# A change to a kernel

A Trainium2 kernel in raw Bass. Each change is traced through the code before it is run; then its result is given, and at the end why.

## The inputs

From the reference program:

~~~python
D_MODEL = 1024
BATCH = 1
SEQ = 256
DEPTH = 1
N_MEM = 256
ATTN_HEADS = 8
HEAD_DIM = 64
D_ATTN = ATTN_HEADS * HEAD_DIM
D_CONV = D_MODEL - D_ATTN
CONV_WIDTH = 31
Q_BLOCK = 128
MEM_HEADS = 4
MEM_HEAD_DIM = D_MODEL // MEM_HEADS
N_GROUPS = 4
EXPERTS_PER_GROUP = 8
N_EXPERTS = N_GROUPS * EXPERTS_PER_GROUP
TOP_K_IN_GROUP = 2
D_EXPERT = D_MODEL // 2
EPS = 1e-6
OFF_Q = 0
OFF_K = OFF_Q + D_ATTN
OFF_V = OFF_K + D_ATTN
OFF_F = OFF_V + D_ATTN
OFF_C = OFF_F + ATTN_HEADS
D_IN = OFF_C + 2 * D_CONV
HG_HEADS = 8
HG_DK = 128
HG_DV = 128
HG_WIDTH = HG_HEADS * HG_DK
HG_VWIDTH = HG_HEADS * HG_DV
HG_CHUNK = 64
NSA_HEADS = 16
NSA_KV = 4
NSA_GROUP = NSA_HEADS // NSA_KV
NSA_DH = 64
NSA_WIDTH = NSA_HEADS * NSA_DH
NSA_KVW = NSA_KV * NSA_DH
CMP_LEN = 32
CMP_STRIDE = 16
CMP_HIDDEN = 256
SEL_BLOCK = 64
SEL_TOPK = 16
WINDOW = 512
Q_BLOCK_2 = 64
ROPE_THETA = 500000.0
ROPE_DIM = NSA_DH // 4
D_FF = 4 * D_MODEL
PLE_DIM = 256
NEG = -1e30
N_IN = int(sum(IN_SIZES))
def setup_inputs(seed=0):
    out = dict(first_inputs(seed))
    for name, value in second_inputs(seed + 1).items():
        if name != "x":
            out[name + "_2"] = value
    return out
def setup_inputs(seed=0):
    import zlib
    import numpy as np
    out = dict(_drawn_inputs(seed))
    spreads = {}
    factors = {'b_dw': 2.804,
     'conv_ln_b': 3.82,
     'norm_mem_g': 4.055,
     'mem_norm_g': 4.771,
     'b_route_group': 21.56,
     'b_route_expert': 36.922,
     'cmp_pe_k_2': 8.0,
     'b_glu': 2.862,
     'norm_ffn_g': 8.0}
    for name, (base, spread) in spreads.items():
        noise = np.random.default_rng([zlib.crc32(name.encode()), seed]).standard_normal(out[name].shape)
        drawn = base * np.exp(spread * noise) if base else spread * noise
        out[name] = jnp.asarray(drawn.astype(out[name].dtype))
    for name, factor in factors.items():
        out[name] = (out[name] * factor).astype(out[name].dtype)
    return out
~~~

## The kernel

This version passes the check below. Parts that the changes do not touch are left out, as marked.

~~~python
from contextlib import ExitStack
import numpy as np
import concourse.bass as bass
from concourse import mybir
F32 = mybir.dt.float32
F32R = mybir.dt.float32r
I32 = mybir.dt.int32
U32 = mybir.dt.uint32
BF16 = mybir.dt.bfloat16
ALU = mybir.AluOpType
ACT = mybir.ActivationFunctionType
AX = mybir.AxisListType
P = 128
T, D = 256, 1024
TT, KT = T // P, D // P
EPS = 1e-6
BIG = 1e30
HEADS, HEAD_DIM = 8, 64
# ... lines 19 to 21 left out
MEM_HEADS, MEM_DIM = 4, 256
# ... lines 23 to 33 left out
NSA_HEADS, NSA_KV, NSA_DH = 16, 4, 64
CMP_LEN, CMP_STRIDE = 32, 16
N_CMP = (T - CMP_LEN) // CMP_STRIDE + 1
CMP_HIDDEN = 256
ROPE_DIM, ROPE_THETA = 16, 500000.0
D_FF = 4 * D
BANKS = 8
SLOT = 4096
# ... lines 42 to 50 left out
def shape_constants():
    cols, parts = {}, []
# ... lines 53 to 63 left out
    half = ROPE_DIM // 2
    inv = (ROPE_THETA ** (-np.arange(half) * 2.0 / ROPE_DIM)).astype(np.float32)
# ... lines 66 to 74 left out
        same = p[:, None] // (2 * L) == p[None, :] // (2 * L)
# ... lines 76 to 83 left out
def unit_table():
    first = [(name, "w_in", 0, KT, start, 512) for name, start in
# ... lines 86 to 88 left out
    second = [(name, "w_in_2", 0, KT, start, 512) for name, start in zip(NAMES_2, IN_2)]
# ... lines 90 to 97 left out
def by_partition(w, k):
    return w.reshape(-1, k, P, w.shape[-1]).transpose(0, 2, 1, 3).reshape(-1, P, k * w.shape[-1])
def quad_pieces(w, k):
    n = w.shape[-1]
    tiles = w.reshape(QUADS, SIDE, -1, k, P, n).transpose(0, 2, 4, 1, 3, 5)
    return tiles.reshape(-1, P, SIDE * k * n)
def quad_column_pieces(w):
    tiles = w.reshape(QUADS, SIDE, 2, 2, P, 2, 512).transpose(0, 5, 2, 4, 1, 3, 6)
# ... lines 106 to 112 stand in the diff
    return np.ascontiguousarray(np.concatenate(parts))
def parameter_columns(inputs):
    return np.ascontiguousarray(np.concatenate([inputs[name].reshape(-1, P) for name, _ in PARAM_ROWS] + [inputs["w_dw"].reshape(-1, P)]).T)
NARROW = [("forget", HEADS), ("route", GROUPS + EXPERTS), ("gates", 3 * NSA_HEADS)]
def narrow_weights(inputs):
    f0 = 3 * D_ATTN
    experts = inputs["w_route_expert"][0].transpose(1, 0, 2).reshape(D, EXPERTS)
    parts = [inputs["w_in"][0][:, f0:f0 + HEADS],
# ... lines 121 to 123 left out
def two_blocks_kernel(nc, d, const_cols, out):
    ctx = ExitStack()
    with ctx:
        sb = lambda name, shape, dt=F32: ctx.enter_context(nc.sbuf_tensor(name, shape, dt))
# ... lines 128 to 135 left out
        small = sb("small", [P, 512])
# ... lines 137 to 143 left out
        ps = ctx.enter_context(nc.psum_tensor("ps", [P, BANKS, 512], F32))
        sems = {}
        def sem(name):
            if name not in sems:
                sems[name] = ctx.enter_context(nc.semaphore(name))
            return sems[name]
        for b in range(BANKS):
            sem(f"bank_filled{b}"), sem(f"bank_drained{b}")
        def page(i, start=0, size=PAGE):
            if i < 12:
                return arena[:, i * PAGE + start:i * PAGE + start + size]
            at = 3 * SLOT + (i - 12) * PAGE
            return ring[:, at + start:at + start + size]
        def parts(i):
            return parts_of_page[12 + i if i < 12 else i - 6][:, :]
        def grid(flat, a):
            return flat.rearrange("p (a b) -> p a b", a=a)
# ... lines 161 to 163 left out
        ident = const("ident")
        param_col, at = {}, 0
# ... lines 166 to 206 left out
        scores_diag, scores_cross = page(8), page(9, 0, 1024)
        factor_diag, factor_row = page(9, 0, 256), page(9, 1664, 256)
# ... lines 209 to 215 stand in the diff
        y_a = grid(page(8), TT)
# ... lines 217 to 223 stand in the diff
        cmp_wk2 = CMP[:, 1024:1280].rearrange("p (c u n) -> p c u n", c=2, u=2)
        cmp_wv2 = CMP[:, 1280:1408].rearrange("p (c n) -> p c n", c=2)
# ... lines 226 to 232 stand in the diff
        pT = grid(page(8, 512, 512), TT)
        ple = grid(page(9), TT)
# ... lines 235 to 241 left out
        o_rest = parts(1).rearrange("p (t k q) -> p k t q", t=TT, k=KT)
        proj_high, proj_rest = [grid(parts(n), KT) for n in (17, 1)]
        x_high, x_rest = [grid(parts(n), KT) for n in (9, 10)]
# ... lines 245 to 251 stand in the diff
            n = dict(NARROW)[name]
            return d["narrow"][:, at:at + KT * n].rearrange("p (k n) -> p k n", k=KT)
# ... lines 254 to 256 left out
        for name, _, _, k, _, n in first_units + second_units:
# ... lines 258 to 286 left out
        pair_stages = {"out": ["out0", "out1"], "mem_o": ["mem_o0", "mem_o1"],
                       "branch_a": ["branch_a0", "branch_a1"], "branch_b": ["branch_b0", "branch_b1"],
                       "out2": ["out2_0", "out2_1"], "ple_gate": ["ple_gate0", "ple_gate1"]}
# ... lines 290 to 297 stand in the diff
        merged_high, merged_rest = [grid(parts(n), KT) for n in (14, 15)]
        last_high, last_rest = [grid(parts(n), KT) for n in (5, 16)]
# ... lines 300 to 305 left out
        for n, (name, _, slot, _, _) in enumerate(units):
# ... lines 307 to 315 left out
        def slot_view(slot, k, n):
            flat = spare[:, 0:k * n] if slot == 6 else ring[:, slot * SLOT:slot * SLOT + k * n]
            return flat.rearrange("p (k n) -> p k n", k=k)
        def expert_halves(tag, m):
            if lies_apart(tag, m):
                return [page(n) for n in place_of(tag, m)[1][1]]
            flat = expert_flat(tag, m)
# ... lines 323 to 341 left out
            return max(m for m in range(PIECES * QUADS) if place_of("moe", m)[1] == place)
# ... lines 343 to 348 stand in the diff
            return ps[:, n % BANKS, :]
        def drained_by(eng, *names):
            for name in names:
                n = fills[name]
                eng.wait_ge(sem(f"bank_drained{n % BANKS}"), n // BANKS + 1)
        blocks1 = [dict(name=f"fa{t}", t=t, nk=P * (t + 1), n=t, scale=HEAD_DIM ** -0.5, heads=HEAD_OF,
                        p=page(9 + t, 0, HEADS * P * (t + 1)).rearrange("p (h k) -> p h k", h=HEADS),
                        pt=(page(9, 1024, 1024) if t == 0 else page(1)).rearrange("p (n q) -> p n q", q=P),
                        q=lambda h, t=t: qT1[64 * (h % 2):64 * (h % 2) + 64, h // 2, t * P:t * P + P],
# ... lines 358 to 366 stand in the diff
                        p=page((6, 7, 17)[n % 3], 0, HEADS * P * (t + 1)).rearrange("p (h k) -> p h k", h=HEADS),
# ... lines 368 to 375 stand in the diff
        def column_half(name, c):
# ... lines 377 to 381 left out
        half_of = lambda t: slice(t * P, t * P + P)
        pair_count = {stage: 4 * n for n, stage in enumerate(pair_stages)}
        turned_count = {"catT": 0, "crossO": 2, "mix2T": 6, "y_aT": 10, "y_bT": 14, "mergedT": 18, "pleT": 22}
# ... lines 385 to 395 left out
        def block_stats(blk):
            return [stat(64 + 24 * blk["n"] + 8 * j, 8) for j in range(3)]
# ... lines 398 to 417 stand in the diff
                    return slot_view(slot, k, n)
# ... lines 419 to 491 left out
                def turn_half(tag, src, t):
                    for f in range(2):
                        bank = open_bank(f"{tag}{t}{f}")
                        for j in range(4):
                            k = 4 * f + j
                            mm = nc.tensor.transpose(bank[:, j * P:j * P + P], src[:, t, k * P:k * P + P], ident)
                        close_bank(mm, f"{tag}{t}{f}")
                def half_turned(tag, t):
                    drained_by(pe, f"{tag}{t}0", f"{tag}{t}1")
# ... lines 501 to 514 left out
                def split_tokens(stage, c, t, before_part):
                    name = pair_stages[stage][c]
                    if (t, c) in before_part:
                        before_part[t, c]()
                    bank = open_bank(f"{name}{t}")
                    for k in range(KT):
                        if (t, c, k) in before_part:
                            before_part[t, c, k]()
                        h, j = k // 4, k % 4
                        if t == 0 and j == 0:
                            pe.wait_ge(sem("pair_rest_ready"), pair_count[stage] + 2 * c + h + 1)
                            if c == 0 and stage in pair_x_ready:
                                pair_x_ready[stage](h)
                        w, w_rest = pair_high[stage][2 * c + h], rest_half(name, h)
                        high, rest = pair_x[stage](k, t)
                        for n, (a, b) in enumerate(((high, w), (high, w_rest), (rest, w))):
                            mm = nc.tensor.matmul(bank, a, b[:, j, :], start=k + n == 0, stop=k == KT - 1 and n == 2)
                    close_bank(mm, f"{name}{t}")
                    unit_last_fill[name] = f"{name}{t}"
                def split_token_pair(stage, before_part):
                    for t in range(TT):
                        for c in range(2):
                            split_tokens(stage, c, t, before_part)
# ... lines 538 to 563 left out
                def scores(blk, beside=None):
                    nk = blk["nk"]
# ... lines 566 to 587 left out
                def turn_probs(blk):
                    pe.wait_ge(sem("probs_ready"), blk["n"] + 1)
                    tiles = HEADS * blk["nk"] // P
                    flat = blk["p"].rearrange("p h (j k) -> p (h j) k", k=P)
                    for f in range(tiles // 4):
                        name = f"{blk['name']}T{f}"
                        bank = open_bank(name)
                        for j in range(4):
                            mm = nc.tensor.transpose(bank[:, j * P:j * P + P], flat[:, 4 * f + j, :], ident)
                        close_bank(mm, name)
                def weigh_values(blk):
                    nj = blk["nk"] // P
                    drained_by(pe, *[f"{blk['name']}T{f}" for f in range(HEADS * nj // 4)])
                    bank = open_bank(f"{blk['name']}O")
                    for n, h in enumerate(blk["heads"]):
                        for j in range(nj):
# ... lines 604 to 609 stand in the diff
                idle_products(10)
                for t in range(TT):
# ... lines 612 to 638 left out
                drained_by(pe, "q0", "q1", "k0", "k1", "v0", "v1")
# ... lines 640 to 739 left out
                nc.tensor.matmul(bank[:, 0:32], const("earlier"), chosen[:, 1, :], start=False, stop=False)
# ... lines 741 to 835 left out
                def more_experts():
                    s, gather, product, turn_hidden, turn_spread, down, scatter = expert_steps("more")
                    with pe.Fori(0, MORE) as n:
# ... lines 839 to 842 left out
                        turn_hidden(n)
                        turn_spread(n)
# ... lines 845 to 851 stand in the diff
                pe.wait_ge(sem("busiest_ready"), 1)
                count = pe.value_load(busiest[0:1, 0:1], min_val=0, max_val=T)
# ... lines 854 to 856 left out
                def first_projection(name):
# ... lines 858 to 868 left out
                    for h in range(2):
                        pe.wait_ge(sem("proj_high_ready"), h + 1)
                        pe.wait_ge(sem("turned_high_ready"), turned_count["mix2T"] + 2 * h + 2)
# ... lines 872 to 875 left out
                        drained_by(pe, f"mix2T0{h}", f"mix2T1{h}")
# ... lines 877 to 982 left out
                drained_by(pe, "cmp_hid")
# ... lines 984 to 989 left out
                drained_by(pe, "cmp_hidT")
# ... lines 991 to 1002 left out
                drained_by(pe, "cmp_kT", *[f"nqT{j}" for j in range(4)])
# ... lines 1004 to 1017 left out
                drained_by(pe, *[f"y_aT{j}" for j in range(4)])
                for t in range(TT):
                    split_tokens("branch_a", 0, t, {})
                for t in range(TT):
                    pe.wait_ge(sem("cmp_probs_ready"), t + 1)
                    bank = open_bank(f"cmpT{t}")
                    for g in range(NSA_KV):
                        mm = nc.tensor.transpose(bank[:, g * P:g * P + P],
# ... lines 1026 to 1062 stand in the diff
                half_turned("mlpT", 0)
                feature_pair(["up0"], xT, lambda: normed_half("mlpT", 1, 6), lambda: half_turned("mlpT", 1))
# ... lines 1065 to 1095 left out
                drained_by(pe, "pT")
# ... lines 1097 to 1120 left out
            def _(dve):
                V = nc.vector
                def step(ins, name="dve_step", wait=True):
                    counted(dve, ins, name, wait)
                def drain(ins, fill, wait=False):
                    drains(dve, ins, fill, wait)
                def wide(ap, shape):
                    return ap.to_broadcast(shape)
# ... lines 1129 to 1135 left out
                def normalize(src, dst, k, name):
                    sums, inv = stat(k, 2), stat(k + 2, 2)
# ... lines 1138 to 1153 left out
                def half_turned(tag, dst, t, gain=None):
                    bank = filled_by(dve, f"{tag}{t}1")
                    o = dst[:, 4:8, t * P:t * P + P]
                    ins = V.tensor_copy(o, grid(bank, 4)) if gain is None else \
                        V.tensor_tensor(o, grid(bank, 4), wide(col(gain, 4, 4).unsqueeze(2), [P, 4, P]), ALU.mult)
                    drain(ins, f"{tag}{t}1")
# ... lines 1160 to 1167 left out
                def softmax(blk):
                    nk = blk["nk"]
                    per = 512 // nk
                    top, _, _ = block_stats(blk)
# ... lines 1172 to 1180 left out
                    step(V.tensor_scalar(top, top, -blk["scale"], None, ALU.mult), "max_ready")
                def probs_turned(blk):
                    flat = blk["pt"]
# ... lines 1184 to 1192 left out
                def pair_rest(stage, c, h):
                    name = pair_stages[stage][c]
                    dve.wait_ge(sem("pair_high_ready"), pair_count[stage] + 2 * c + h + 1)
                    step(V.tensor_tensor(rest_half(name, h), split_half(name, h), pair_high[stage][2 * c + h].bitcast(F32), ALU.subtract),
                         "pair_rest_ready", wait=False)
                def half_rest(tag, high, rest, t):
                    for f in range(2):
                        four = slice(4 * f, 4 * f + 4)
                        bank = filled_by(dve, f"{tag}{t}{f}")
                        dve.wait_ge(sem("turned_high_ready"), turned_count[tag] + 2 * t + f + 1)
                        drain(V.tensor_tensor(rest[:, four, half_of(t)], grid(bank, 4), high[:, four, half_of(t)].bitcast(F32), ALU.subtract),
                              f"{tag}{t}{f}")
# ... lines 1205 to 1208 left out
                def inverse_sums(blk):
                    dve.wait_ge(sem("probs_ready"), blk["n"] + 1)
                    _, sums, inv = block_stats(blk)
                    step(V.reciprocal(inv, sums))
# ... lines 1213 to 1239 left out
                            dve.wait_ge(sem("dve_step"), counts["dve_step"] - len(blocks) + 1)
# ... lines 1241 to 1336 left out
                    dve.wait_ge(sem("turned_high_ready"), turned_count["catT"] + h + 1)
# ... lines 1338 to 1373 left out
                    dve.wait_ge(sem("turned_high_ready"), turned_count["crossO"] + f + 1)
# ... lines 1375 to 1503 left out
                    s, build_choose, build_gated, drain_picked, gate_hidden = expert_steps("more", QUADS)
# ... lines 1505 to 1513 left out
                        dve.wait_ge(sem("turned_high_ready"), turned_count["mix2T"] + 2 * f + t + 1)
# ... lines 1515 to 1610 left out
                half = ROPE_DIM // 2
# ... lines 1612 to 1626 left out
                for n, L in enumerate(LEVELS, 1):
# ... lines 1628 to 1642 left out
                    if n == 4:
                        dve.wait_ge(sem("gnorm_landed"), 16)
                        drained_by(dve, *[f"hg{c}{t}" for c in range(2) for t in range(TT)])
                        for t in range(TT):
                            g = grid(hg[:, t, :], HG_HEADS)
                            step(V.tensor_tensor(g, g, wide(gnorm.unsqueeze(1), [P, HG_HEADS, P]), ALU.mult), wait=False)
                    for h in range(2 if n < len(LEVELS) else 0):
                        split_rest("proj", 5 + n, h)
                drained_by(dve, *[f"nq{c}{t}" for c in range(2) for t in range(TT)])
# ... lines 1652 to 1655 left out
                drained_by(dve, *[f"kv{c}{t}" for c in range(3) for t in range(TT)])
# ... lines 1657 to 1678 left out
                for kv, key in enumerate("kv"):
                    for f in range(2):
                        bank = filled_by(dve, f"{key}cT{f}")
                        tokens = bank.rearrange("p (g n j u) -> p g n j u", g=2, j=8, u=2)
                        for half_ in range(2):
                            dst = windows[:, kv, half_, :, :].rearrange("p (g n) j -> p g n j", g=4)
                            offset = col(f"cmp_pe_{key}_2", 8 * half_, 8).unsqueeze(1).unsqueeze(1)
                            ins = V.tensor_tensor(dst[:, 2 * f:2 * f + 2], tokens[:, :, half_:half_ + N_CMP, :, 0],
                                                  wide(offset, [P, 2, N_CMP, 8]), ALU.add)
# ... lines 1688 to 1694 stand in the diff
                pair_rest("branch_a", 0, 1)
                softmax(blocks2[1])
                bank = filled_by(dve, "cmp_kT")
                drain(V.tensor_copy(cmp_kT, bank[:, 0:4 * N_CMP]), "cmp_kT")
                for j in range(4):
                    bank = filled_by(dve, f"y_aT{j}")
                    two = slice(2 * j, 2 * j + 2)
                    dve.wait_ge(sem("turned_high_ready"), turned_count["y_aT"] + j + 1)
                    drain(V.tensor_tensor(y_a_rest[:, two, :], grid(bank, 2), y_a_high[:, two, :].bitcast(F32), ALU.subtract), f"y_aT{j}")
# ... lines 1704 to 1709 left out
                seen, bias = grid(const("cmp_seen"), TT), grid(const("cmp_bias"), TT)
                tops = [stat(0, 16), stat(16, 16)]
                for t in range(TT):
                    live = cmp_p[:, t, :, 0:N_CMP]
                    for odd in range(2):
# ... lines 1715 to 1717 left out
                        drain(V.tensor_tensor(own, scored, wide(bias[:, t, :].unsqueeze(1).unsqueeze(1), [P, 2, 4, N_CMP]), ALU.add),
                              f"cmpS{t}{odd}", wait=True)
                    step(V.tensor_reduce(tops[t], live, AX.X, ALU.max))
# ... lines 1721 to 1727 stand in the diff
                        drain(ins, "cmp_v", wait=True)
                for t in range(TT):
                    live = cmp_p[:, t, :, 0:N_CMP]
# ... lines 1731 to 1776 stand in the diff
                        cut = slice(c * 512, c * 512 + 512)
                        drain(V.tensor_tensor(mix_b[:, t, cut], mix_b[:, t, cut], bank, ALU.mult), f"branch_b{c}{t}", wait=True)
# ... lines 1779 to 1786 left out
                def add_normed(src, k, t, gain, done="dve_step", cuts=1):
# ... lines 1788 to 1791 left out
                    for c in range(cuts):
                        cut = slice(c * D // cuts, (c + 1) * D // cuts)
# ... lines 1794 to 1800 stand in the diff
                half_rest("mergedT", merged_high, merged_rest, 0)
                for h in range(2):
# ... lines 1803 to 1806 left out
                for t in range(TT):
                    for c in range(2):
                        drained_by(dve, f"out2_{c}{t}")
# ... lines 1810 to 1817 left out
                for c in range(8):
# ... lines 1819 to 1821 left out
                    for f in range(2):
                        if c:
                            split_rest("mlp", c, f)
                        drained_by(dve, f"up{c}{f}")
                        step(V.tensor_tensor(blocks[f], blocks[f], blocks[f], ALU.mult), "ff_squared", wait=False)
                    for f in range(2):
                        dve.wait_ge(sem("ff_high_ready"), 2 * c + f + 1)
                        step(V.tensor_tensor(rests[f], blocks[f], highs[f].bitcast(F32), ALU.subtract), "ff_ready", wait=False)
# ... lines 1830 to 1834 left out
                for t in range(TT):
                    drained_by(dve, f"down0{t}")
# ... lines 1837 to 1839 left out
                for t in range(TT):
                    drained_by(dve, f"down1{t}")
# ... lines 1842 to 1855 left out
            def _(act):
                S = nc.scalar
                def step(ins, name="act_step", wait=True):
                    counted(act, ins, name, wait)
                def drain(ins, fill, wait=False):
                    drains(act, ins, fill, wait)
                def half_turned(tag, dst, t, gain=None):
                    bank = filled_by(act, f"{tag}{t}0")
                    if gain is None:
                        ins = S.copy(dst[:, 0:4, t * P:t * P + P], grid(bank, 4))
                    else:
                        for k in range(4):
                            ins = S.activation(dst[:, k, t * P:t * P + P], bank[:, k * P:k * P + P], ACT.Copy, scale=col(gain, k))
                    drain(ins, f"{tag}{t}0")
# ... lines 1870 to 1882 left out
                def exponentials(blk):
                    act.wait_ge(sem("max_ready"), blk["n"] + 1)
                    top, sums, _ = block_stats(blk)
# ... lines 1886 to 1917 left out
                def pair_split(stage, c, h):
                    name = pair_stages[stage][c]
                    act.wait_ge(sem(f"weights_landed{unit_at[name][1]}"), landed_value[name])
                    step(S.copy(pair_high[stage][2 * c + h], split_half(name, h)), "pair_high_ready", wait=False)
                def half_high(tag, high, t):
                    for f in range(2):
                        bank = filled_by(act, f"{tag}{t}{f}")
                        step(S.copy(high[:, 4 * f:4 * f + 4, half_of(t)], grid(bank, 4)), "turned_high_ready", wait=False)
# ... lines 1926 to 1997 left out
                for f in range(2):
# ... lines 1999 to 2004 left out
                    for t in range(TT):
                        act.wait_ge(sem("cross_max_ready"), 2 * f + t + 1)
                        bank = filled_by(act, f"crossS{t}{f}")
                        for j in range(2):
                            h = 2 * f + j
                            ins = S.activation(prob2[:, t, h, :], bank[:, j * T:j * T + T], ACT.Exp, bias=top2[:, t, h:h + 1],
                                               scale=MEM_DIM ** -0.5, accum_out=sum2[:, t, h:h + 1])
# ... lines 2012 to 2028 left out
                for t in range(TT):
                    tops = stat(44 + 8 * t, 8)
# ... lines 2031 to 2119 left out
                for n in range(1, len(LEVELS) + 1):
# ... lines 2121 to 2126 left out
                    if n == 1:
# ... lines 2128 to 2130 left out
                        drain(ins, "sel_gates", wait=True)
# ... lines 2132 to 2135 left out
                for key, dst, n in (("nqT", nqT, 4), ("nq_rotT", nq_rotT, 4), ("ksT", ksT, 1), ("kwT", kwT, 1)):
                    if key == "ksT":
                        root()
                    for f in range(n):
                        bank = filled_by(act, f"{key}{f}")
                        drain(S.copy(dst[:, 2 * f:2 * f + 2, :], grid(bank, 2)), f"{key}{f}")
# ... lines 2142 to 2148 left out
                drain(S.copy(cmp_hidT, grid(bank[:, 0:2 * P], 2)), "cmp_hidT")
                pair_split("branch_a", 0, 1)
                for j in range(4):
                    bank = filled_by(act, f"y_aT{j}")
                    step(S.copy(y_a_high[:, 2 * j:2 * j + 2, :], grid(bank, 2)), "turned_high_ready", wait=False)
# ... lines 2154 to 2159 left out
                drained_by(act, *[f"g{b}{c}{t}" for b in "ab" for c in range(2) for t in range(TT)])
                step(S.activation(sel_gates, sel_gates, ACT.Sigmoid), "sel_gates_ready", wait=False)
# ... lines 2162 to 2164 left out
                for h in range(2):
                    pair_split("branch_a", 1, h)
# ... lines 2167 to 2188 stand in the diff
                pair_split("out2", 1, 1)
                def residual(t):
# ... lines 2191 to 2198 left out
                drained_by(act, "mlpT00", "mlpT01", "mlpT10", "mlpT11")
                step(S.copy(x_high, xT), "x_high_ready", wait=False)
# ... lines 2201 to 2203 left out
                for c in range(8):
# ... lines 2205 to 2210 left out
                    for f in range(2):
                        act.wait_ge(sem("ff_squared"), 2 * c + f + 1)
                        step(S.copy(ff_high[c // 2][:, blocks[f], :], ffT[c // 2][:, blocks[f], :]), "ff_high_ready", wait=False)
# ... lines 2214 to 2238 left out
            def _(pool):
# ... lines 2240 to 2250 left out
                pool.dma_start(w_gates, narrow("gates")).then_inc(sem("gates_landed"), 16)
                with nc.allow_non_contiguous_dma("small weights, read once"):
# ... lines 2253 to 2259 stand in the diff
                filled_by(pool, "branch_b01")
                pool.dma_start(gain_ple, d["norm_ple_2"][0].partition_broadcast(P)).then_inc(sem("gains_landed"), 16)
            @block.sync
            def _(sp):
# ... lines 2264 to 2295 left out
                def load_piece(tag, m, quad, u):
# ... lines 2297 to 2300 left out
                    else:
                        sp.dma_start(expert_flat(tag, m).unsqueeze(1), src).then_inc(expert_landed(tag, m)[0], 16)
# ... lines 2303 to 2392 left out
~~~

## The check

Each version is built for the chip and then run in the instruction-level simulator with its race detector on. The run must end, and the outputs must be finite and agree with the reference within bounds. A version can fail by a data race, a semaphore race, a deadlock, NaN or inf, wrong values, a read of memory that it has not written, or a refusal by the build. The simulator fills memory that was never written with NaN and refuses most reads of bytes that still belong to an earlier tile.

## Change 1, to the kernel above

~~~diff
--- before.py
+++ after.py
@@ -106,7 +106,9 @@
     return tiles.reshape(-1, P, SLOT)
 def unit_rows(inputs):
     first, second = unit_table()
-    parts = [by_partition(inputs[w][0][r:r + k * P, c:c + n], k) for _, w, r, k, c, n in first + second]
+    by_name = {w: inputs[w][0] for _, w, _, _, _, _ in first + second}
+    by_name["w_branch_b_2"] = by_name["w_branch_b_2"].reshape(2, 2, NSA_HEADS // NSA_KV, NSA_DH, D).transpose(0, 2, 1, 3, 4).reshape(D, D)
+    parts = [by_partition(by_name[w][r:r + k * P, c:c + n], k) for _, w, r, k, c, n in first + second]
     parts = [a.reshape(P, KT, 2, 256).transpose(0, 2, 1, 3) if unit[0] in BY_COLUMNS else a for a, unit in zip(parts, first + second)]
     parts = [a.reshape(P, KT, 2, 4, 64).transpose(0, 1, 3, 2, 4) if unit[0] in ("nq0", "nq1") else a for a, unit in zip(parts, first + second)]
     parts = [a.reshape(-1) for a in parts]
@@ -209,7 +211,7 @@
         hv, hg = grid(page(10), TT), grid(page(11), TT)
         gnorm = page(9, 1024, 128)
         w_gates = page(9, 1152, KT * 48).rearrange("p (k n) -> p k n", k=KT)
-        sel_gates = grid(page(9, 1536, 96), TT)
+        sel_gates = grid(small[:, 352:352 + 96], TT)
         nq, nq_rot = grid(page(12), TT), grid(page(13), TT)
         nkv = ring[:, 3 * SLOT + 2 * PAGE:3 * SLOT + 2 * PAGE + TT * 1536].rearrange("p (t n) -> p t n", t=TT)
         mix_a, mix_b = grid(page(16), TT), grid(page(10), TT)
@@ -217,7 +219,7 @@
         nqT, nq_rotT = grid(page(3), KT), grid(page(4), KT)
         ksT, kwT = grid(page(5, 0, 512), 2), grid(page(5, 512, 512), 2)
         windows = page(7, 0, 4 * 4 * N_CMP * 8).rearrange("p (s b m j) -> p s b m j", s=2, b=2, j=8)
-        y_b = grid(page(1), TT)
+        scales = [grid(page(1, 1024 * n, 1024), HEADS) for n in range(2)]
         cmp_p = page(9, 0, 1024).rearrange("p (t h n) -> p t h n", t=TT, h=NSA_HEADS)
         cmp_pT = page(13, 0, 1024).rearrange("p (t g q) -> p t g q", t=TT, g=NSA_KV)
         CMP = page(15)
@@ -226,7 +228,7 @@
         cmp_hid = CMP[:, 1408:1664]
         cmp_hidT = CMP[:, 1664:1920].rearrange("p (c n) -> p c n", c=2)
         cmp_kT = CMP[:, 1920:1980]
-        cmp_v = page(13, 1024, 1024).rearrange("p (g n) -> p g n", g=NSA_KV)
+        cmp_v = page(13, 1024, 256).rearrange("p (g n) -> p g n", g=NSA_KV)
         ffT = [grid(page(3 + n), KT) for n in range(4)]
         mlp_out = grid(page(7), TT)
         p_tok = grid(page(8, 0, 512), TT)
@@ -245,7 +247,7 @@
         ff_high = [grid(parts(14 + n), KT) for n in range(4)]
         ff_rest = [grid(parts(3 + n), KT) for n in range(4)]
         gain_final, gain_mix = page(10, 0, 1024), page(12, 0, 1024)
-        gain_mlp, gain_ple = page(12, 1024, 1024), page(13, 0, 1024)
+        gain_mlp, gain_ple = page(12, 1024, 1024), page(8, 1024, 1024)
         rows = lambda w, k: w.rearrange("(k p) n -> p k n", k=k)
         def narrow(name):
             at = KT * sum(n for other, n in NARROW[:[other for other, _ in NARROW].index(name)])
@@ -290,8 +292,8 @@
         pair_high = {"out": [grid(parts_of_page[n][:, :], KT // 2) for n in (24, 25, 10, 11)],
                      "mem_o": [grid(parts(n), KT // 2) for n in (2, 4, 3, 7)],
                      "branch_a": [grid(parts(n), KT // 2) for n in (17, 1, 3, 12)],
-                     "branch_b": [grid(parts(n), KT // 2) for n in (13, 3, 4, 5)],
-                     "out2": [grid(parts(n), KT // 2) for n in (6, 17, 9, 3)],
+                     "branch_b": [grid(parts(n), KT // 2) for n in (9, 3, 4, 5)],
+                     "out2": [grid(parts(n), KT // 2) for n in (6, 17, 13, 3)],
                      "ple_gate": [grid(parts(n), KT // 2) for n in (3, 14, 4, 15)]}
         y_a_high, y_a_rest = [grid(parts(n), KT) for n in (11, 2)]
         y_b_high, y_b_rest = [grid(parts(n), KT) for n in (2, 11)]
@@ -343,6 +345,11 @@
         sum_banks = [7, 0, 2, 1]
         product_banks, down_banks, gather_banks, spread_bank = [3, 4], [5, 6], [5, 6], 4
         fills, unit_last_fill = {}, {}
+        used, held, turn = [0] * BANKS, set(), [0]
+        def next_bank():
+            while turn[0] % BANKS in held:
+                turn[0] += 1
+            return turn[0] % BANKS
         def filled_by(eng, name):
             n = fills[name]
             eng.wait_ge(sem(f"bank_filled{n % BANKS}"), n // BANKS + 1)
@@ -358,9 +365,9 @@
                         k=lambda h, nk: kT1[64 * (h % 2):64 * (h % 2) + 64, h // 2, 0:nk],
                         v=lambda h, j: v1[:, j, h * 64:h * 64 + 64], bias=True) for t in range(TT)]
         blocks2 = []
-        for branch, (kT, v0) in enumerate(((ksT, 768), (kwT, 1280))):
-            for t in range(TT):
-                for half in range(2):
+        for t in range(TT):
+            for half in range(2):
+                for branch, (kT, v0) in enumerate(((ksT, 768), (kwT, 1280))):
                     n = len(blocks2)
                     blocks2.append(dict(
                         name=f"nsa{branch}{t}{half}", t=t, nk=P * (t + 1), n=2 + n, scale=1.0, branch=branch, half=half, heads=range(HEADS),
@@ -368,8 +375,8 @@
                         pt=page((8, 12)[n % 2], 0, HEADS * P * (t + 1)).rearrange("p (n q) -> p n q", q=P),
                         q=lambda h, t=t, half=half: nq_rotT[64 * (h // 4):64 * (h // 4) + 64, 4 * half + h % 4, t * P:t * P + P],
                         k=lambda h, nk, kT=kT, half=half: kT[64 * (h // 4):64 * (h // 4) + 64, half, 0:nk],
-                        v=lambda h, j, v0=v0, half=half: nkv[:, j, v0 + (2 * half + h // 4) * 64:v0 + (2 * half + h // 4) * 64 + 64],
-                        bias=False))
+                        v=lambda u, j, v0=v0, half=half: nkv[:, j, v0 + (2 * half + u) * 64:v0 + (2 * half + u) * 64 + 64],
+                        out=f"y_bT{t}{half}", bias=False))
         def split_half(name, h):
             _, slot, k, n = unit_at[name]
             return slot_view(slot, k, n)[:, 4 * h:4 * h + 4, :]
@@ -398,20 +405,26 @@
         with nc.Block() as block:
             @block.tensor
             def _(pe):
-                def open_bank(name):
-                    n = fills[name] = len(fills)
-                    if n >= BANKS:
-                        pe.wait_ge(sem(f"bank_drained{n % BANKS}"), n // BANKS)
-                    return ps[:, n % BANKS, :]
+                def open_bank(name, hold=False):
+                    b = next_bank()
+                    fills[name] = used[b] * BANKS + b
+                    if used[b]:
+                        pe.wait_ge(sem(f"bank_drained{b}"), used[b])
+                    used[b] += 1
+                    turn[0] += 1
+                    if hold:
+                        held.add(b)
+                    return ps[:, b, :]
                 def idle_products(n):
-                    m = len(fills)
-                    if m >= BANKS:
-                        pe.wait_ge(sem(f"bank_drained{m % BANKS}"), m // BANKS)
+                    b = next_bank()
+                    if used[b]:
+                        pe.wait_ge(sem(f"bank_drained{b}"), used[b])
                     bits = ident.bitcast(BF16)
                     for _ in range(n):
-                        nc.tensor.matmul(ps[:, m % BANKS, 0:T], bits[:, 0:P], bits, start=True, stop=True)
+                        nc.tensor.matmul(ps[:, b, 0:T], bits[:, 0:P], bits, start=True, stop=True)
                 def close_bank(ins, name):
                     ins.then_inc(sem(f"bank_filled{fills[name] % BANKS}"), 1)
+                    held.discard(fills[name] % BANKS)
                 def use(name):
                     _, slot, k, n = unit_at[name]
                     pe.wait_ge(sem(f"weights_landed{slot}"), landed_value[name])
@@ -604,6 +617,36 @@
                             mm = nc.tensor.matmul(bank[:, h * 64:h * 64 + 64], blk["pt"][:, n * nj + j, :], blk["v"](h, j),
                                                   start=j == 0, stop=j == nj - 1)
                     close_bank(mm, f"{blk['name']}O")
+                def scale_probs(blk):
+                    pe.wait_ge(sem("scales_ready"), blk["n"] - 1)
+                    scale = scales[blk["n"] % 2]
+                    nj = blk["nk"] // P
+                    flat = blk["p"].rearrange("p h (j k) -> p (h j) k", k=P)
+                    for f in range(HEADS * nj // 4):
+                        name = f"{blk['name']}T{f}"
+                        bank = open_bank(name)
+                        for j in range(4):
+                            mm = nc.tensor.matmul(bank[:, j * P:j * P + P], flat[:, 4 * f + j, :], scale[:, (4 * f + j) // nj, :], start=True, stop=True)
+                        close_bank(mm, name)
+                def compressed_values(t, half):
+                    o = by_out[t, half] = open_bank(f"y_bT{t}{half}", hold=True)
+                    for i in range(4):
+                        r = slice(32 * i, 32 * i + 32)
+                        for u in range(2):
+                            nc.tensor.matmul(o[64 * u:64 * u + 64, i * P:i * P + P], cmp_v[r, 2 * half + u, :], cmp_pT[r, t, 2 * half + u, :],
+                                             start=True, stop=False)
+                def add_values(blk):
+                    nj = blk["nk"] // P
+                    o = by_out[blk["t"], blk["half"]]
+                    drained_by(pe, *[f"{blk['name']}T{f}" for f in range(HEADS * nj // 4)])
+                    probs = blk["pt"].rearrange("p (h j) q -> p h j q", j=nj)
+                    for j in range(nj):
+                        for u in range(2):
+                            mm = nc.tensor.matmul(o[64 * u:64 * u + 64, :], blk["v"](u, j), probs[:, 4 * u:4 * u + 4, j, :],
+                                                  start=False, stop=blk["branch"] == 1 and j == nj - 1)
+                    if blk["branch"] == 1:
+                        close_bank(mm, blk["out"])
+                by_out = {}
                 pe.wait_ge(sem("ident_landed"), 16)
                 for t in range(TT):
                     normed_half("mixT", t, t + 1)
@@ -845,7 +888,7 @@
                         for c in range(2):
                             down(n, c)
                             scatter(n, c)
-                assert len(fills) % BANKS == product_banks[0]
+                assert next_bank() == product_banks[0]
                 for b in range(BANKS):
                     pe.wait_ge(sem(f"bank_drained{b}"), len([v for v in fills.values() if v % BANKS == b]))
                 experts(0, MIDDLE)
@@ -1026,37 +1069,32 @@
                                                  cmp_p[:, t, 4 * g:4 * g + 4, :].rearrange("p h n -> p (h n)"), ident)
                     close_bank(mm, f"cmpT{t}")
                 scores(blocks2[2])
-                turn_probs(blocks2[0])
-                drained_by(pe, "cmpT0", "cmpT1")
-                drained_by(pe, "cmp_v")
-                for t in range(TT):
-                    for f in range(2):
-                        bank = open_bank(f"cmpO{t}{f}")
-                        for j in range(2):
-                            mm = nc.tensor.matmul(bank[:, j * 256:j * 256 + 256], cmp_pT[:, t, 2 * f + j, :], cmp_v[:, 2 * f + j, :],
-                                                  start=True, stop=True)
-                        close_bank(mm, f"cmpO{t}{f}")
+                scale_probs(blocks2[0])
                 for t in range(TT):
                     split_tokens("branch_a", 1, t, {})
-                for i in range(3, len(blocks2) + 3):
+                drained_by(pe, "cmpT0", "cmpT1", "cmp_v")
+                for i in range(3, len(blocks2) + 2):
                     if i < len(blocks2):
                         scores(blocks2[i])
                     if i - 2 < len(blocks2):
-                        turn_probs(blocks2[i - 2])
-                    weigh_values(blocks2[i - 3])
-                    if i == len(blocks2) + 1:
-                        pe.wait_ge(sem("y_b_ready"), 1)
-                        turn_half("y_bT", y_b, 0)
-                def y_b_second():
-                    pe.wait_ge(sem("y_b_ready"), 2)
-                    turn_half("y_bT", y_b, 1)
+                        scale_probs(blocks2[i - 2])
+                    blk = blocks2[i - 3]
+                    if blk["branch"] == 0:
+                        compressed_values(blk["t"], blk["half"])
+                    add_values(blk)
                 def merged(t):
                     pe.wait_ge(sem("merged_ready"), t + 1)
                     turn_half("mergedT", mix_a, t)
                 def merged_first():
                     merged(0)
                 half_turned("y_bT", 0)
-                split_token_pair("branch_b", {(0, 1): y_b_second, (1, 0): lambda: half_turned("y_bT", 1), (1, 1): merged_first})
+                split_tokens("branch_b", 0, 0, {})
+                add_values(blocks2[-1])
+                split_tokens("branch_b", 1, 0, {})
+                half_turned("y_bT", 1)
+                split_tokens("branch_b", 0, 1, {})
+                merged_first()
+                split_tokens("branch_b", 1, 1, {})
                 half_turned("mergedT", 0)
                 split_token_pair("out2", {(0, 1): lambda: merged(1), (1, 0): lambda: half_turned("mergedT", 1),
                                           (1, 1, 4): lambda: normed_half("mlpT", 0, 5)})
@@ -1688,7 +1726,7 @@
                         drain(ins, f"{key}cT{f}")
                 gate_recurrence(1)
                 filled_by(dve, "nq_rotT3")
-                step(V.memset(page(13, 1024, 1024), 0.0), wait=False)
+                step(V.memset(cmp_v, 0.0), wait=False)
                 step(V.memset(page(9, 0, 1024), 0.0), wait=False)
                 pair_rest("branch_a", 0, 0)
                 softmax(blocks2[0])
@@ -1721,7 +1759,7 @@
                     step(V.tensor_tensor(live, live, wide(tops[t].unsqueeze(2), [P, NSA_HEADS, N_CMP]), ALU.subtract), "cmp_shifted")
                 bank = filled_by(dve, "cmp_v")
                 for h in range(4):
-                    ins = V.tensor_copy(cmp_v[32 * h:32 * h + N_CMP, :, h * 64:h * 64 + 64], grid(bank[0:N_CMP, 0:256], 4))
+                    ins = V.tensor_copy(cmp_v[32 * h:32 * h + N_CMP, :, :], grid(bank[0:N_CMP, 0:256], 4))
                     if h < 3:
                         step(ins)
                     else:
@@ -1731,46 +1769,43 @@
                     dve.wait_ge(sem("cmp_exp_ready"), t + 1)
                     step(V.tensor_reduce(tops[t], live, AX.X, ALU.add))
                     step(V.reciprocal(tops[t], tops[t]))
+                    dve.wait_ge(sem("sel_gates_ready"), 1)
+                    step(V.tensor_tensor(tops[t], tops[t], sel_gates[:, t, 0:NSA_HEADS], ALU.mult))
                     step(V.tensor_tensor(live, live, wide(tops[t].unsqueeze(2), [P, NSA_HEADS, N_CMP]), ALU.mult))
                     step(V.tensor_tensor(live, live, wide(seen[:, t, :].unsqueeze(1), [P, NSA_HEADS, N_CMP]), ALU.mult), "cmp_probs_ready")
                 gate_branch_a(0)
                 for h in range(2):
                     pair_rest("branch_a", 1, h)
+                def gated_scales(blk):
+                    at = 16 * (blk["branch"] + 1) + 8 * blk["half"]
+                    _, _, inv = block_stats(blk)
+                    inverse_sums(blk)
+                    step(V.tensor_tensor(inv, inv, sel_gates[:, blk["t"], at:at + 8], ALU.mult))
+                    step(V.tensor_tensor(scales[blk["n"] % 2], wide(ident.unsqueeze(1), [P, HEADS, P]), wide(inv.unsqueeze(2), [P, HEADS, P]), ALU.mult),
+                         "scales_ready", wait=False)
+                def output_rest_b(t, half_):
+                    four = slice(4 * half_, 4 * half_ + 4)
+                    bank = filled_by(dve, f"y_bT{t}{half_}")
+                    dve.wait_ge(sem("turned_high_ready"), turned_count["y_bT"] + 2 * t + half_ + 1)
+                    drain(V.tensor_tensor(y_b_rest[:, four, half_of(t)], grid(bank, 4), y_b_high[:, four, half_of(t)].bitcast(F32), ALU.subtract),
+                          f"y_bT{t}{half_}")
+                gated_scales(blocks2[0])
                 softmax(blocks2[2])
-                inverse_sums(blocks2[0])
                 probs_turned(blocks2[0])
-                dve.wait_ge(sem("sel_gates_ready"), 1)
-                for t in range(TT):
-                    for f in range(2):
-                        bank = filled_by(dve, f"cmpO{t}{f}")
-                        g = sel_gates[:, t, 8 * f:8 * f + 8].unsqueeze(2)
-                        drain(V.tensor_tensor(grid(y_b[:, t, f * 512:f * 512 + 512], HEADS), grid(bank, HEADS), wide(g, [P, HEADS, 64]), ALU.mult),
-                              f"cmpO{t}{f}", wait=True)
-                def nsa_out(blk):
-                    t, half_, branch = blk["t"], blk["half"], blk["branch"]
-                    _, _, inv = block_stats(blk)
-                    at = 16 * (branch + 1) + 8 * half_
-                    step(V.tensor_tensor(inv, inv, sel_gates[:, t, at:at + 8], ALU.mult))
-                    bank = filled_by(dve, f"{blk['name']}O")
-                    tmp_ = page(9, 1024, 512)
-                    drain(V.tensor_tensor(grid(tmp_, HEADS), grid(bank, HEADS), wide(inv.unsqueeze(2), [P, HEADS, HEAD_DIM]), ALU.mult),
-                          f"{blk['name']}O", wait=True)
-                    y = y_b[:, t, half_ * 512:half_ * 512 + 512]
-                    step(V.tensor_tensor(y, y, tmp_, ALU.add), "y_b_ready" if branch and half_ else "dve_step")
                 pair_rest("branch_b", 0, 0)
                 gate_branch_a(1)
-                for i in range(3, len(blocks2) + 3):
+                for i in range(3, len(blocks2) + 2):
+                    if i - 2 < len(blocks2):
+                        gated_scales(blocks2[i - 2])
                     if i < len(blocks2):
                         softmax(blocks2[i])
                     if i - 2 < len(blocks2):
-                        inverse_sums(blocks2[i - 2])
                         probs_turned(blocks2[i - 2])
-                    if i == len(blocks2) + 1:
-                        pair_rest("branch_b", 0, 1)
-                    if i == len(blocks2) + 2:
-                        half_rest("y_bT", y_b_high, y_b_rest, 0)
-                        pair_rest("branch_b", 1, 0)
-                    nsa_out(blocks2[i - 3])
+                    blk = blocks2[i - 3]
+                    if blk["branch"] == 1:
+                        output_rest_b(blk["t"], blk["half"])
+                    if i >= len(blocks2):
+                        pair_rest("branch_b", (i - len(blocks2) + 1) // 2, (i - len(blocks2) + 1) % 2)
                 def merge(t):
                     for c in range(2):
                         bank = filled_by(dve, f"branch_b{c}{t}")
@@ -1794,7 +1829,7 @@
                         step(V.scalar_tensor_tensor(out=x[:, t, cut], in0=src[:, t, cut], scalar=v, in1=x[:, t, cut], op0=ALU.mult, op1=ALU.add),
                              done, wait=cuts == 1)
                 pair_rest("branch_b", 1, 1)
-                half_rest("y_bT", y_b_high, y_b_rest, 1)
+                output_rest_b(1, 1)
                 for h in range(2):
                     pair_rest("out2", 0, h)
                 merge(0)
@@ -2167,22 +2202,25 @@
                 for t in range(TT):
                     bank = filled_by(act, f"cmpT{t}")
                     drain(S.copy(cmp_pT[:, t, :, :], grid(bank, NSA_KV)), f"cmpT{t}")
+                def output_high_b(t, half):
+                    bank = filled_by(act, f"y_bT{t}{half}")
+                    step(S.copy(y_b_high[:, 4 * half:4 * half + 4, half_of(t)], grid(bank, 4)), "turned_high_ready", wait=False)
                 for i in range(2, len(blocks2) + 2):
                     probs_turned(blocks2[i - 2])
+                    if i > 2 and blocks2[i - 3]["branch"] == 1:
+                        output_high_b(blocks2[i - 3]["t"], blocks2[i - 3]["half"])
                     if i < len(blocks2):
                         exponentials(blocks2[i])
                     if i == 2:
-                        filled_by(act, "cmpO11")
                         pair_split("branch_b", 0, 0)
                         filled_by(act, "branch_a11")
                         pair_split("branch_b", 0, 1)
-                for h in range(2):
-                    pair_split("branch_b", 1, h)
-                half_high("y_bT", y_b_high, 0)
+                    if i == len(blocks2) - 1:
+                        pair_split("branch_b", 1, 0)
+                pair_split("branch_b", 1, 1)
                 for h in range(2):
                     pair_split("out2", 0, h)
-                half_high("y_bT", y_b_high, 1)
-                act.wait_ge(sem("y_b_ready"), TT)
+                output_high_b(1, 1)
                 pair_split("out2", 1, 0)
                 half_high("mergedT", merged_high, 0)
                 filled_by(act, "branch_b01")
@@ -2253,7 +2291,7 @@
                     for u in range(2):
                         pool.dma_start(cmp_wk2[:, :, u, :], rows(d["cmp_wk2_2"][0], 2)).then_inc(sem("cmp_w2_landed"), 16)
                     pool.dma_start(cmp_wv2, rows(d["cmp_wv2_2"][0], 2)).then_inc(sem("cmp_w2_landed"), 16)
-                filled_by(pool, "y_bT10")
+                filled_by(pool, "y_bT11")
                 for dst, name in ((gain_mix, "norm_post_mix_2"), (gain_mlp, "norm_post_mlp_2")):
                     pool.dma_start(dst, d[name][0].partition_broadcast(P)).then_inc(sem("gains_landed"), 16)
                 pool.dma_start(p_tok, d["p_2"][0, 0].rearrange("(t p) n -> p t n", p=P)).then_inc(sem("p_landed"), 16)
~~~

### Trace

1. Hunks, in order.
   - `unit_rows` permutes the rows of `w_branch_b_2`.
   - `sel_gates` moves from page 9 to `small[:, 352:448]`.
   - `y_b` goes, and `scales` takes page 1.
   - `cmp_v` shrinks to 256 columns at page 13.
   - `gain_ple` moves to page 8, and `pair_high` pages 9 and 13 trade places.
   - `next_bank`, `used`, `held` and `turn` replace the bank count.
   - `blocks2` is reordered to t, half, branch, and gains `out=`.
   - PE gains `scale_probs`, `compressed_values` and `add_values`, and its loop is rearranged.
   - DVE gains `gated_scales` and `output_rest_b`, and loses `nsa_out`.
   - ACT gains `output_high_b`, and Pool waits on `y_bT11`.

2. Weight rows. The reshape `(2, 2, 4, 64, D)` indexes half, u, r, d, and the transpose gives half, r, u, d. Chunk `k = 4*half + r` therefore holds partition `64*u + d`. The new output writes partition `64u + d`, column `i*P + q`, with chunk `4*half_ + i` in `y_b_high[:, 4*half:...]`. The layouts agree.

3. `sel_gates` at 352..447 of `small`. `stat(64 + 24*n + 8*j, 8)` at n = 9, j = 2 ends at 64 + 216 + 16 + 8 = 304. Whether `stat` indexes `small` with an offset, and what else lives there, stands in left-out lines. No overlap is shown.

4. Bank numbering. `fills[name] = used[b] * BANKS + b` keeps `n % BANKS` as the bank and `n // BANKS + 1` as its fill count. With `used[b] == 1` the opener waits for `bank_drained{b} >= 1`, which is the earlier fill's drain. For a held bank, say b = 3, `next_bank` skips it until `close_bank` discards it. At most one output is held at a time, since (t, half) pairs are consecutive in `blocks2`. No cycle comes from the hold: seven banks keep turning.

5. `scales` and the order of its writers. Does DVE overwrite `scales[0]` for block index 2 while PE still reads it for index 0? `inverse_sums` waits `probs_ready` for index 2. ACT posts that in `exponentials(blocks2[2])`, which follows `probs_turned(blocks2[0])` in ACT's own order, and DVE ran its own `probs_turned(blocks2[0])` earlier. Between them those wait on index 0's turned fills, so the reads are over. `scales_ready` is waited at `blk["n"] - 1`: n = 2 gives 1, n = 9 gives 8, matching eight increments. Page 1 also carries `branch_a` half 1 through `parts(1)`. `gate_branch_a(0)` precedes the first write and consumes the `branch_a0` results.

6. Page moves.
   - Page 9 holds `cmp_p` until PE transposes `cmpT0` and `cmpT1`. ACT waits both fills before `pair_split("branch_b", 0, 0)` writes it.
   - Page 4, `nq_rotT`, receives `pair_split("branch_b", 1, 0)` at i = 7. That follows `exponentials(blocks2[7])`, whose `max_ready` needs the last scores.
   - Page 13 receives `out2` half 2 after `output_high_b(1, 1)`, which waits `y_bT11` filled. The last read of `cmp_pT` and `cmp_v` is earlier in that same bank.
   - `p_tok` and `gain_mix` go to pages 8 and 12 after `y_bT11`, whose last matmul reads index 7's `pt` in page 12. Index 6's, in page 8, is earlier still.

7. Cross-engine counts. `turned_high_ready` for `y_bT` increments in the order (0,0), (0,1), (1,0), (1,1): ACT at i = 4, 6, 8 and after the loop. DVE waits 14 + 2t + half + 1, or 15, 16, 17, 18, in the same order. `pair_rest("branch_b", ...)` runs (0,0), then (0,1) at i = 8, (1,0) at i = 9, then (1,1). PE adds `blocks2[7]` after `split_tokens("branch_b", 0, 0, {})`, which needs only rests (0,0) and (0,1). DVE produces these by i = 8, before it waits for `y_bT11`. No mutual wait appears.

8. `compressed_values(0, 0)`, run by hand. The bank `o` is one 2 KiB bank of 512 fp32 columns.
   - i = 0, u = 0: rows 0..31, output partitions 0..63, columns 0..127, `start=True, stop=False`.
   - i = 0, u = 1: partitions 64..127, same columns.
   - i = 1, u = 0: rows 32..63, partitions 0..63, columns 128..255, again `start=True`.
   - i = 3 ends at columns 384..511.

   What does each repeated start do to the columns already written? The Trainium skill (PSUM) states that the first-matmul flag clears the written bits of the whole 2 KiB bank on the quadrants that the output touches, leaving data in place. So i = 1, u = 0 clears the bits of columns 0..127 on partitions 0..63, set at i = 0. i = 2 clears columns 0..255, and i = 3 clears 0..383. The u = 1 matmuls do the same to partitions 64..127. After the loop only columns 384..511 have their bits set. The data of all four stands.

9. Does anything later depend on those bits? `add_values` writes `o[64*u:64*u + 64, :]`, all 512 columns, with `start=False`. At branch 0, j = 0, columns 384..511 have bits set and accumulate. Columns 0..383 have bits clear, so the matmul overwrites the compressed values and sets the bits. Branch 1 then adds correctly onto that. Three of every four heads lose the compressed-attention term, for every t and half, on every schedule. The next line, `close_bank`, signals nothing about it.

10. Could the earlier style excuse this? In `weigh_values`, several heads share a bank with `start=j == 0`, but each head's group finishes before the next start. Here the groups stay open across starts, so the lost bits matter.

11. A second question at the same lines: the four i values use row tiles 0, 32, 64 and 96, all into one bank and the same quadrants, with no wait between. The Trainium skill (PSUM) says that different row tiles writing one bank and quadrant at once raise a collision on the chip. The columns are disjoint and all are issued by one engine. `blocks2` scores group by `h // 4`, which keeps a bank's heads on one row tile. Whether the race detector counts this pair is not shown, so it is a possible bank conflict beside a certain numeric loss.

12. Legality of the rest. `scale_probs` uses a [128,128] stationary operand and a [128,128] slice of `scales`, both SBUF. `add_values` uses a [128,64] stationary operand and 512 moving columns. Output starts are partitions 0 and 64. DVE's `scales` product has two SBUF inputs and reads `ident`. `cmp_v` is zeroed by `V.memset(cmp_v, 0.0)` before the four copies, so the pad rows of the 32-row tiles are finite.

13. Weighing. The synchronization and page moves traced above close. By the Trainium skill (PSUM), the bits cleared by the repeated `start=True` are lost, and with them most of the compressed branch. A row-tile bank conflict is possible and would be met earlier if it is detected, but it is less sure. The forecast is that the run ends with finite but wrong values.

Verdict before the run: it gives wrong values (chance of passing: 9 in 100).

### Result

The version failed with a data race.

~~~text
PsumBankConflict: PSUM bank conflict (core 0): PE WRITE(ps) and the earlier PE WRITE(ps) both use PSUM bank 5, partitions 0-31, and nothing orders them: the earlier instruction is PE instruction #3671 and engine PE is only synchronized with PE instructions through #3654. PSUM collision: two Tensor Engine matmuls from different row tiles (stationary operands at SBUF partitions 0 and 32, tiling mode 32x64) write the same PSUM bank quadrant (partitions 0-63 and 0-63) without ordering. The PE array runs different row tiles of one tiling mode concurrently; on trn2 this is NRT error 1004 (PSUM_COLLISION) at 4 or more fp32 columns per matmul and silently wrong sums at 1-2 columns.
Prior Instruction I-4493 :  PE Matmult wait:S[bank_drained5]>=25 out=[dt.float32@ps_set+2560:[[4096, 64], [1, 128]]] in=[dt.float32@ring_set+14336:[[24576, 32], [1, 128]], dt.float32@ring_set+15360:[[24576, 32], [1, 64]]] start_tensor_calc=True stop_tensor_calc=False tile_size=(32, 64) tile_position=(0, 0) 
Current Instruction I-4495 :  PE Matmult out=[dt.float32@ps_set+2688:[[4096, 64], [1, 128]]] in=[dt.float32@ring_set+800768:[[24576, 32], [1, 128]], dt.float32@ring_set+801792:[[24576, 32], [1, 64]]] start_tensor_calc=True stop_tensor_calc=False tile_size=(32, 64) tile_position=(32, 0) 
~~~

## Trying a fix

Step 11 found this. I-4493 and I-4495 are `compressed_values` at i = 0 and i = 1, u = 0: positions (0, 0) and (32, 0), PSUM offsets 2560 and 2688, bank 5. Its repair needs one row tile; for the lost bits of steps 8 and 9 the patch uses a single start per column tile.

~~~diff
--- before.py
+++ after.py
@@ -229,5 +229,5 @@
         cmp_hidT = CMP[:, 1664:1920].rearrange("p (c n) -> p c n", c=2)
         cmp_kT = CMP[:, 1920:1980]
-        cmp_v = page(13, 1024, 256).rearrange("p (g n) -> p g n", g=NSA_KV)
+        cmp_v = page(13, 1024, 1024).rearrange("p (g n) -> p g n", g=NSA_KV)
         ffT = [grid(page(3 + n), KT) for n in range(4)]
         mlp_out = grid(page(7), TT)
@@ -632,8 +632,7 @@
                     o = by_out[t, half] = open_bank(f"y_bT{t}{half}", hold=True)
                     for i in range(4):
-                        r = slice(32 * i, 32 * i + 32)
                         for u in range(2):
-                            nc.tensor.matmul(o[64 * u:64 * u + 64, i * P:i * P + P], cmp_v[r, 2 * half + u, :], cmp_pT[r, t, 2 * half + u, :],
-                                             start=True, stop=False)
+                            nc.tensor.matmul(o[64 * u:64 * u + 64, i * P:i * P + P], cmp_v[:, 2 * half + u, 64 * i:64 * i + 64],
+                                             cmp_pT[:, t, 2 * half + u, :], start=i == 0, stop=False)
                 def add_values(blk):
                     nj = blk["nk"] // P
@@ -1760,5 +1759,5 @@
                 bank = filled_by(dve, "cmp_v")
                 for h in range(4):
-                    ins = V.tensor_copy(cmp_v[32 * h:32 * h + N_CMP, :, :], grid(bank[0:N_CMP, 0:256], 4))
+                    ins = V.tensor_copy(cmp_v[32 * h:32 * h + N_CMP, :, h * 64:h * 64 + 64], grid(bank[0:N_CMP, 0:256], 4))
                     if h < 3:
                         step(ins)
~~~

With block-diagonal `cmp_v`, each product contracts all 128 rows and zeros remove the other heads, so every write uses one row tile. Only i = 0 clears bits; later columns overwrite, and `add_values` accumulates on all 512. The wider `cmp_v` takes page 13 columns 1024 to 2047, as before the change, and `out2` enters only after `y_bT11`. A second fault in left-out lines, such as an overlap in `small`, remains the main risk. Chance of passing: 80 in 100.

The patched version passed the check.

The run confirms that the patched version passes the whole check; it was not run on a chip. The patch cures the fault by leaving one row tile and adds no wait. It gives up the 256-column `cmp_v` and the possible overlap of the four row tiles. The separate effect of `start=i == 0` was not tested alone. The try's words "Its repair needs one row tile" are too strict: a semaphore wait for one row tile's matmuls before the next row tile's, or a separate bank for each row tile, would also keep them from colliding. The lost bits would still need their own repair where groups share a bank.

## Why change 1 failed

The message and the Trainium skill (PSUM) give the deciding rule: different row tiles of one tiling mode may not write one bank and quadrant at once, disjoint columns do not help, and program order on the Tensor engine does not separate them. Before the change, each `cmpO` product read all 128 partitions, so it had one row tile, and nothing accumulated onto it later. A chip would be harmed: at 128 columns per matmul both sources give error 1004.

The trace in hindsight. Step 11 found the fault, stating the rule and the four row tiles, then set it aside: "Whether the race detector counts this pair is not shown". The check's text lists a race detector, the Trainium skill (PSUM) calls the collision a hardware error, and no wait is printed between the matmuls. Step 13 then ranked it as "possible" and "less sure", though it grants that the conflict would be met earlier if detected. Its forecast of "finite but wrong values" is false, since the run stopped at the conflict.

Steps 8 and 9 hold by the same page. That second fault was not reached in the failing run, and the patched version removes it along with the first, so neither run shows it by itself.

Step 5's "`gate_branch_a(0)` precedes the first write and consumes the `branch_a0` results" rests on a helper whose body is left out.

To carry over. When matmuls of one tiling mode read their operands from different row tiles, check whether they write the same PSUM bank and quadrant with no wait or explicit drain between them; disjoint columns and queue order do not make that safe.
